# A change to a kernel

A Trainium2 kernel in raw Bass. Each change is traced through the code before it is run; then its result is given, and at the end why.

## The inputs

From the reference program:

~~~python
D_MODEL = 2048
BATCH = 1
SEQ = 256
DEPTH = 1
ATTN_WIDTH = D_MODEL // 2
ATTN_HEAD_DIM = 128
N_ATTN_HEADS = ATTN_WIDTH // ATTN_HEAD_DIM
SSM_WIDTH = D_MODEL - ATTN_WIDTH
SSM_HEAD_DIM = 64
N_SSM_HEADS = SSM_WIDTH // SSM_HEAD_DIM
N_SSM_GROUPS = 2
SSM_HEADS_PER_GROUP = N_SSM_HEADS // N_SSM_GROUPS
D_STATE = 128
SSM_CONV = 4
SSM_CHUNK = 256
SSM_CONV_CH = SSM_WIDTH + 2 * N_SSM_GROUPS * D_STATE
MOBA_BLOCK = 256
MOBA_TOPK = 3
MOBA_Q_CHUNK = 32
REL_BUCKETS = 32
REL_MAX_DIST = 128
FFN_DIM = 5632
FFN_CONV = 3
IN_COLS = 3 * ATTN_WIDTH + 2 * SSM_WIDTH + 2 * N_SSM_GROUPS * D_STATE + N_SSM_HEADS
EPS = 1e-6
D_MIX = D_MODEL
D_RWKV = D_MIX // 2
RWKV_HEAD = 64
RWKV_HEADS = D_RWKV // RWKV_HEAD
D_POOL = D_MIX - D_RWKV
POOL_WINDOWS = (2, 4, 8, 16)
N_POOL_GROUPS = len(POOL_WINDOWS)
POOL_GROUP = D_POOL // N_POOL_GROUPS
DECAY_LORA = max(32, int(round(1.8 * D_RWKV ** 0.5 / 32)) * 32)
AAA_LORA = max(32, int(round(1.8 * D_RWKV ** 0.5 / 32)) * 32)
def setup_inputs(seed=0):
    out = dict(first_inputs(seed))
    for name, value in second_inputs(seed + 1).items():
        if name != "x":
            out[name + "_2"] = value
    return out
def setup_inputs(seed=0):
    import zlib
    import numpy as np
    out = dict(_drawn_inputs(seed))
    spreads = {}
    factors = {'b_ada': 3.378,
     'norm_mix_g': 2.854,
     'attn_norm_g': 4.889,
     'conv_ssm_b': 8.0,
     'd_skip': 21.514,
     'ssm_norm_g': 4.38,
     'norm_ffn_g': 3.214,
     'conv_ffn_b': 8.0,
     'b_ada_2': 3.534,
     'w2_2': 2.808,
     'a0_2': 5.474,
     'ln_x_w_2': 5.15,
     'ln_x_b_2': 33.223,
     'pool_b_2': 21.428,
     'conv_b_2': 8.0,
     'pool_scale_2': 3.737,
     'norm2_g_2': 3.203}
    for name, (base, spread) in spreads.items():
        noise = np.random.default_rng([zlib.crc32(name.encode()), seed]).standard_normal(out[name].shape)
        drawn = base * np.exp(spread * noise) if base else spread * noise
        out[name] = jnp.asarray(drawn.astype(out[name].dtype))
    for name, factor in factors.items():
        out[name] = (out[name] * factor).astype(out[name].dtype)
    return out
~~~

## The kernel

This version passes the check below. Parts that the changes do not touch are left out, as marked.

~~~python
from contextlib import ExitStack
import numpy as np
import concourse.bass as bass
from concourse import mybir
F32 = mybir.dt.float32
F32R = mybir.dt.float32r
ALU = mybir.AluOpType
ACT = mybir.ActivationFunctionType
AX_X = mybir.AxisListType.X
P = 128
D = 2048
T = 256
KT = D // P
# ... lines 14 to 17 left out
EPS = 1e-6
# ... lines 19 to 30 left out
FFN_A, FFN_B = 12, 10
AHEAD = 4
UNIT = 2048
IN1, OUT1, UP1A, UP1B = 2, 10, 14, 26
C_LORA, C_POOL, C_RKV, OUT2, UP2A, UP2B = 36, 38, 42, 54, 70, 82
# ... lines 36 to 43 left out
U_DN1B = U_UP1B + 4 * FFN_B
U_LORA = U_DN1B + 2 * FFN_B
# ... lines 46 to 49 left out
U_DN2A = U_UP2A + 4 * FFN_A
U_UP2B = U_DN2A + 2 * FFN_A
U_DN2B = U_UP2B + 4 * FFN_B
# ... lines 53 to 56 left out
def slot_of(i, u0):
    return (u0 + i) % 4
SHIFT_M, SCALE_M, GATE_M, SHIFT_F, SCALE_F, GATE_F = (KT * i for i in range(6))
MODS = 6 * KT
# ... lines 61 to 109 left out
class Steps:
# ... lines 111 to 117 left out
    def link(self, ins):
        self.add(ins)
        self.settle()
def build_program(nc, a, out):
    with ExitStack() as ctx:
        def sem(name):
            return ctx.enter_context(nc.semaphore(name))
        def sb(stack, name, shape, dt=F32):
            return stack.enter_context(nc.sbuf_tensor(name, shape, dt))
        with ExitStack() as under:
            w_lo = sb(under, "w_lo", [P, 4, UNIT], F32R)
        w_raw = sb(ctx, "w_raw", [P, 4, UNIT])
        w_hi = sb(ctx, "w_hi", [P, 4, UNIT], F32R)
# ... lines 131 to 144 left out
        mod = sb(ctx, "mod", [P, 2 * MODS])
        gain = sb(ctx, "gain", [P, KT])
        half_shift = sb(ctx, "half_shift", [P, 1])
        ident = sb(ctx, "ident", [P, P])
        ones = sb(ctx, "ones", [P, P])
# ... lines 150 to 152 left out
        rstd = sb(ctx, "rstd", [P, 2, T])
# ... lines 154 to 156 left out
        ps = ctx.enter_context(nc.psum_tensor("ps", [P, 8, 512], F32))
        with ExitStack() as s:
            first_raw = sb(s, "first_raw", [P, 4, D])
        with ExitStack() as s:
            hid_hi = sb(s, "hid_hi", [P, 2 * FFN_A, T], F32R)
            hid_lo = sb(s, "hid_lo", [P, 2 * FFN_A, T], F32R)
            conv_y = sb(s, "conv_y", [P, 2, 4, T])
            silu_g = sb(s, "silu_g", [P, 2, T])
# ... lines 165 to 222 left out
        scratch = nc.dram_tensor("bias_rows", [HEADS, 384], F32, kind="Internal")
# ... lines 224 to 226 left out
        hi_ready, lo_ready = sem("hi_ready"), sem("lo_ready")
        units_used = sem("units_used")
# ... lines 229 to 232 left out
        sq_ready, sq_used, var_ready, root_ready, rstd_ready = (
            sem("sq_ready"), sem("sq_used"), sem("var_ready"), sem("root_ready"), sem("rstd_ready"))
        n_t, n_hi, n_lo = sem("n_t"), sem("n_hi"), sem("n_lo")
        x_ready = sem("x_normed")
        hid_tap, hid_silu, hid_prod, hid_hi_s, hid_lo_s = (
            sem("hid_tap"), sem("hid_silu"), sem("hid_prod"), sem("hid_hi_ready"), sem("hid_lo_ready"))
        down_evac = sem("down_evac")
# ... lines 240 to 244 left out
        def pcol(name, j=0, n=1, rows=P):
            return par[0:rows, PCOL[name] + j:PCOL[name] + j + n]
        def at(t3, j):
            return t3[:, bass.ds(j, 1), :].rearrange("p a t -> p (a t)")
        def col(t2, j):
            return t2[:, bass.ds(j, 1)]
        def pc(name, j):
            return par[:, bass.ds(PCOL[name] + j, 1)]
        made = {}
        def S(name):
# ... lines 255 to 265 stand in the diff
            return ps[:, b, a0:a1]
        def chunk_runs(eng, c0, c1, e0, body):
            n = (c1 - c0) // 2
            if n >= 2:
                with eng.Fori(0, n) as i:
                    body(i * 2 + c0, (e0 + c0) % 2)
# ... lines 272 to 275 left out
        def down_order(e_next):
            first = 8 * (e_next % 2)
            return [(first + j) % KT for j in range(KT)]
        block = ctx.enter_context(nc.Block())
        @block.sync
        def _(sp):
            def load_w(u, slot, first=False):
                if not first:
                    sp.wait_ge(units_used, u - 1)
                src = a["w_stream"][bass.ds(u, 1)].rearrange("a p n -> p (a n)")
                sp.dma_start(w_raw[:, slot], src).then_inc(w_loaded[slot], 16)
# ... lines 287 to 295 left out
            def load_first_ada(q):
                if q >= 4:
                    sp.wait_ge(ada_done, q - 3)
                src = a["ada_stream"][first_pair(q)]
                sp.dma_start(first_raw[:, q % 4], src).then_inc(first_loaded[q % 4], 16)
            sp.dma_start(ada_c[:], a["c"].partition_broadcast(P)).then_inc(c_in, 16)
            sp.dma_start(ones[:], a["consts"][:, CCOL["ones"]:CCOL["ones"] + P]).then_inc(con_in, 16)
# ... lines 303 to 322 left out
            for b in range(2):
# ... lines 324 to 327 left out
                src = bass.AP(tensor=scratch, offset=b * 4 * 384, ap=[[1, P], [384, 4], [1, T]])
                sp.dma_start(bias[b][:], src).then_inc(bias_in[b], 16)
            units(U_OUT1 + 4, U_LORA + 4)
            sp.wait_ge(x_ready, 16)
# ... lines 332 to 335 left out
            def load_lora_wa(i):
                src = a["lora_wa"][2 * i:2 * i + 2].rearrange("a p n -> p a n")
                sp.dma_start(lora_wa[:], src).then_inc(lora_wa_in, 16)
            def load_lora_g(i):
                src = a["lora_g"][2 * i:2 * i + 2].rearrange("a p k n -> p a k n")
                sp.dma_start(lora_g[:], src).then_inc(lora_g_in, 16)
# ... lines 342 to 367 left out
            for j in range(4):
                sp.wait_ge(x_ready, 16 + 4 * j + 4)
                sp.dma_start(out[:, 4 * j:4 * j + 4], x[:, 4 * j:4 * j + 4]).then_inc(stored, 16)
            sp.wait_ge(stored, 64)
        def ssm_head(pe, mm, h):
# ... lines 373 to 376 left out
            xs = slice(64 * h, 64 * h + 64)
# ... lines 378 to 402 left out
        def wkv_pe(pe, mm, pair, i):
# ... lines 404 to 529 left out
            for s, g, b in both:
                pe.wait_ge(S("u"), of(i, 4, 3, s))
                for k, src, n in ((0, u_tok[s], 0), (1, tok[s][:, 2], 2)):
                    for t in range(2):
                        for h, p in enumerate(HALVES):
                            for e, rows in enumerate(HALVES):
                                last = mm(ps[rows, b + h, T + t * 64:T + t * 64 + 64], src[p, t, rows],
                                          mats[s][p, 2 * e + t, n, :], start=k == 0 and t == 0, stop=k == 1 and t == 1,
                                          skip_group_check=True)
# ... lines 539 to 559 left out
        def _(pe):
            mm = nc.tensor.matmul
            pe.nop().then_inc(units_used, 2)
            def stat(s, tiles=None, b=0):
                if s:
                    pe.wait_ge(var_ready, s)
                for k in tiles or range(STATS[s]):
                    q = sq_base[s] + k
                    pe.wait_ge(sq_ready, q + 1)
                    mm(bank(b), ones[:], tmp[:, q % 4], start=k == 0, stop=k == STATS[s] - 1).then_inc(sq_used, 1)
            def three(o, hi, lo, r_hi, r_lo, first, last, **kw):
                mm(o, hi, r_hi, start=first, stop=False, **kw)
                mm(o, hi, r_lo, start=False, stop=False, **kw)
                return mm(o, lo, r_hi, start=False, stop=last, **kw)
            def chunk(u0, e0, n0, kind, n_all=UNITS, i0=0):
                def body(c, par_):
                    pe.wait_ge(act_evac, c + (e0 + 1))
                    pe.wait_ge(dve_evac, c + (e0 + 1))
                    for i in range(i0, 4):
                        pe.wait_ge(lo_ready, 4 * c + (u0 + i + 1))
                        pe.wait_ge(n_lo, min(n0 + (16 if kind == "tile" else 4 * i + 4), n_all))
                        w_h, w_l = w_hi[:, slot_of(i, u0)], w_lo[:, slot_of(i, u0)]
                        if kind == "tile":
                            for k in range(KT):
                                w = slice(k * P, k * P + P)
                                last = three(bank(4 * par_ + i), w_h[:, w], w_l[:, w], h_hi[:, k], h_lo[:, k],
                                             k == 0, k == KT - 1)
                        elif kind == "cols":
                            for kk in range(4):
                                k = 4 * i + kk
                                for j in range(4):
                                    w = slice(kk * 512 + j * P, kk * 512 + j * P + P)
                                    last = three(bank(4 * par_ + j), w_h[:, w], w_l[:, w], h_hi[:, k],
                                                 h_lo[:, k], k == 0, k == KT - 1)
                        else:
                            for kk in range(4):
                                k = 4 * i + kk
                                w = slice(kk * 512, kk * 512 + 512)
                                for j in range(2):
                                    o, t = ps[:, 4 * par_ + j, :], slice(j * P, j * P + P)
                                    mm(o, h_hi[:, k, t], w_h[:, w], start=k == 0, stop=False)
                                    mm(o, h_lo[:, k, t], w_h[:, w], start=False, stop=False)
# ... lines 602 to 608 stand in the diff
                    for i in range(4):
                        pe.wait_ge(hid_lo_s, 2 * b + (hc0 + i // 2 + 1))
                        pe.wait_ge(lo_ready, 4 * b + (u0 + i + 1))
                        w_h, w_l = w_hi[:, slot_of(i, u0)], w_lo[:, slot_of(i, u0)]
                        for j in range(16):
                            w = slice(j * P, j * P + P)
                            o = ps[:, j // 2, (j % 2) * T:(j % 2) * T + T]
                            last = three(o, w_h[:, w], w_l[:, w], at(hid_hi, 4 * b + i),
                                         at(hid_lo, 4 * b + i), first and i == 0 and j % 2 == 0, False,
# ... lines 618 to 625 stand in the diff
            def pair(u, n, k0, first, n0=None, ks=(0, 8)):
                if first and ks[0] == 0:
                    opens(n)
                pe.wait_ge(lo_ready, u + 1)
                w_h, w_l = w_hi[:, u % 4], w_lo[:, u % 4]
                for k in range(*ks):
                    if n0 is not None:
                        pe.wait_ge(n_lo, n0 + k + 1)
                    for j in range(2):
                        w = slice(k * 256 + j * P, k * 256 + j * P + P)
                        last = three(ps[:, n % 2, j * T:j * T + T], w_h[:, w], w_l[:, w], h_hi[:, k0 + k], h_lo[:, k0 + k],
                                     first and k == 0 and j == 0, False, skip_group_check=True)
                if ks[1] == 8:
                    last.then_inc(units_used, 1)
            def lora_tile(i):
                u = U_LORA + i
                pe.wait_ge(lo_ready, u + 1)
                w_h, w_l = w_hi[:, u % 4], w_lo[:, u % 4]
                o = ps[:, (C_LORA + i // 2) % 2, (i % 2) * T:(i % 2) * T + T]
                for k in range(KT):
                    if i == 0:
                        pe.wait_ge(n_lo, N_H2 + k + 1)
                    w = slice(k * P, k * P + P)
                    last = three(o, w_h[:, w], w_l[:, w], h_hi[:, k], h_lo[:, k], k == 0, k == KT - 1)
                last.then_inc(units_used, 1)
            pe.wait_ge(con_in, 16)
            stat(0)
            for k in range(KT):
                pe.wait_ge(n_lo, N_H1 + k + 1)
                pe.wait_ge(lo_ready, U_QK + k + 1)
                w_h, w_l = w_hi[:, k % 4], w_lo[:, k % 4]
# ... lines 657 to 660 left out
                last.then_inc(units_used, 1)
# ... lines 662 to 703 left out
            for b in range(2):
                pe.wait_ge(S("probs"), b + 1)
                for i in range(4):
                    for j, src in enumerate((256, 0, 128)):
                        last = nc.tensor.transpose(ps[:, 4 * b + i, j * P:j * P + P], logit[b][:, i, src:src + P], ident[:])
# ... lines 709 to 717 left out
            stat(3)
            chunk_runs(pe, 0, 4, OUT1, chunk(U_OUT1, OUT1, N_ATT, "cols", N_F1))
            stat(4)
            chunk_runs(pe, 0, FFN_A, UP1A, chunk(U_UP1A, UP1A, N_F1, "cols"))
            down(U_DN1A, 0, UP1B, 2 * FFN_A)
            pe.wait_ge(down_evac, 2)
# ... lines 724 to 732 stand in the diff
            opens(C_LORA + 1)
            lora_tile(2)
            for j in range(4):
                for h in range(2):
                    pair(U_POOL + 2 * j + h, C_POOL + j, 8 * h, h == 0)
            def rkv_first(n):
# ... lines 739 to 754 left out
            for i in range(HT // 2):
                wkv_pe(pe, mm, pair, i)
            for j in range(8):
                pair(U_OUT2 + 8 + j, OUT2 + 8 + j, 0, True, None if j else N_RWKV)
                if j >= 2:
                    stat(7, (2 * j - 4, 2 * j - 3), 7)
# ... lines 761 to 772 stand in the diff
            after = beside(i + 1)[0][0] if i < 3 else units[6]
            if i:
                hi_unit(units[1])
                evac(i, 2)
            for s, g, b in both:
                act.wait_ge(S("wk_free"), g + 1)
            for s, g, b in both:
                act.wait_ge(S("lora_mm"), g + 1)
                A(wk[s][:, 0], ps[:, b, 0:T], ACT.Sigmoid, bias=pcol("w0", g))
                A(wk[s][:, 2], ps[:, b + 1, 0:T], ACT.Sigmoid, bias=pcol("a0", g)).then_inc(S("gates"), 1)
            for s, g, b in both:
                act.wait_ge(S("kk"), g + 1)
                A(wtmp[s][:, 3], wk[s][:, 3], ACT.Square).then_inc(S("kk_sq"), 1)
            act.wait_ge(dve_evac, rkv_chunk(i, 2)[0] + 3)
            if i == 3:
                act.nop().then_inc(act_evac, 16)
# ... lines 789 to 797 left out
            for s, g, b in both:
                act.wait_ge(S("kk_floor"), g + 1)
                A(wtmp[s][:, 3], wtmp[s][:, 3], ACT.Ln, scale=float(2 ** LN_SHIFT)).then_inc(S("kk_ln"), 1)
            for s, g, b in both:
                act.wait_ge(S("kk_ln"), g + 1)
                A(wtmp[s][:, 3], wtmp[s][:, 3], ACT.Exp, scale=-0.5, bias=half_shift[:, 0:1]).then_inc(S("kk_rsqrt"), 1)
            for s, g, b in both:
# ... lines 805 to 807 left out
                A(wtmp[s][:, 0], wtmp[s][:, 0], ACT.Exp, scale=-EXPM05).then_inc(S("decay_exps"), 1)
# ... lines 809 to 832 left out
            if i == 2:
                act.wait_ge(n_t, N_RWKV + 4)
                act.wait_ge(units_used, U_OUT2 + 2)
# ... lines 836 to 839 left out
            for s, g, b in both:
                act.wait_ge(S("y_centred"), g + 1)
                A(wtmp[s][:, 0], wk[s][:, 0], ACT.Square).then_inc(S("y_sq"), 1)
            if i == 2:
                nc.scalar.copy(h_hi[:, 0:4], y_raw[:]).then_inc(n_hi, 4)
            for s, g, b in both:
                act.wait_ge(S("y_var"), g + 1)
                A(wtmp[s][:, 1], wtmp[s][:, 1], ACT.Ln).then_inc(S("y_ln"), 1)
            for s, g, b in both:
                act.wait_ge(S("y_ln"), g + 1)
                A(wtmp[s][:, 1], wtmp[s][:, 1], ACT.Exp, scale=-0.5).then_inc(S("y_rsqrt"), 1)
# ... lines 851 to 855 left out
        def _(act):
            A = nc.scalar.activation
            act.nop().then_inc(act_evac, 2)
            def hi(c, i, u0):
                if absent(c, i, u0):
                    return
                slot = slot_of(i, u0)
                act.wait_ge(w_loaded[slot], 16 * c + 16 * ((u0 + i) // 4 + 1))
                act.wait_ge(units_used, 4 * c + (u0 + i - 1))
                nc.scalar.copy(w_hi[:, slot], w_raw[:, slot]).then_inc(hi_ready, 1)
            def hi_unit(u):
                act.wait_ge(w_loaded[u % 4], 16 * (u // 4 + 1))
                if u >= 4:
                    act.wait_ge(units_used, u - 1)
# ... lines 870 to 880 stand in the diff
                    A(tmp[:, q % 4], src, ACT.Square).then_inc(sq_ready, 1)
            def root(s):
                act.wait_ge(var_ready, s + 1)
                A(rstd[:, s % 2], rstd[:, s % 2], ACT.Sqrt).then_inc(root_ready, 1)
            def norm(n0, dst, shifts):
                for k in range(len(shifts)):
                    act.wait_ge(n_t, n0 + k + 1)
                    A(h_hi[:, dst + k], tmp[:, (n0 + k) % 4], ACT.Identity, bias=shifts[k]).then_inc(n_hi, 1)
            def stream(u0, e0, c0, c1, evac, u_next):
# ... lines 890 to 900 left out
                hi(0, 0, u_next)
# ... lines 902 to 906 left out
            xs = [x[:, k] for k in range(KT)]
            zero = [pcol("zero")] * KT
            act.wait_ge(c_in, 16)
            A(ada_c[:], ada_c[:], ACT.Silu).then_inc(c_ready, 1)
# ... lines 911 to 915 left out
            for k in range(KT):
                act.wait_ge(n_t, N_H1 + k + 1)
                A(h_hi[:, k], tmp[:, k % 4], ACT.Identity, bias=mod[:, SHIFT_M + k:SHIFT_M + k + 1]).then_inc(n_hi, 1)
                if k:
                    hi_unit(U_QK + k + 1)
            act.wait_ge(units_used, U_QK + KT + 2)
# ... lines 922 to 924 left out
            def in1_evac(c, par_):
                chunk_done(c, U_IN1)
                if c == 0:
                    act.wait_ge(units_used, U_IN1 + 7)
                    act.nop().then_inc(act_evac, 1)
                elif c < 4:
                    for i in range(4):
                        j = 4 * (c - 1) + i
                        last = A(xbc[:, j], bank(4 * par_ + i), ACT.Identity, bias=pcol("ssm_cb", j),
                                 scale=pcol("ssm_cw", 4 * j + 3))
                    last.then_inc(act_evac, 1)
                elif c < 6:
                    j = 4 * (c - 4)
                    A(z_ssm[:, j:j + 4], ps[:, 4 * par_:4 * par_ + 4, 0:T], ACT.Silu).then_inc(act_evac, 1)
# ... lines 939 to 941 left out
            def in1_silu(c, par_):
                if 1 <= c < 4:
                    act.wait_ge(dve_evac, c + (IN1 + 3))
                    A(xbc[:, 4 * (c - 1):4 * c], xbc[:, 4 * (c - 1):4 * c], ACT.Silu).then_inc(S("xbc_silu"), 1)
            for c in range(1, 8):
# ... lines 947 to 952 left out
                if c == 3:
                    act.wait_ge(S("dt_in"), 1)
                    A(sp_w[:, 1], sp_w[:, 1], ACT.Exp).then_inc(S("dt_exp"), 1)
                    act.wait_ge(par_in, 16)
                    A(sp_w[:, 4, 0:1], pcol("a_log", rows=16), ACT.Exp).then_inc(S("dt_exp"), 1)
# ... lines 958 to 960 left out
            for h in range(SSM_HEADS):
                act.wait_ge(S("decay_diff"), h + 1)
                A(lm[:, h % 4], lm[:, h % 4], ACT.Exp).then_inc(S("decay"), 1)
# ... lines 964 to 969 left out
            for b in range(2):
                act.wait_ge(S("logits"), b + 1)
                A(logit[b][:], logit[b][:], ACT.Exp).then_inc(S("exps"), 1)
# ... lines 973 to 982 left out
            def skip_evac(u0):
                def f(c, par_):
                    act.nop().then_inc(act_evac, 1)
                return (f, none, none)
            def hidden(e0, u0, hc0, par_name):
                def taps(c, par_):
                    chunk_done(c, u0)
                    for i in range(4):
                        o = 16 * c + 4 * i + 16 * (hc0 % (FFN_A + FFN_B))
                        last = A(conv_y[:, par_, i], bank(4 * par_ + i), ACT.Identity, bias=pc(par_name, o + 3),
                                 scale=pc(par_name, o + 2))
                    last.then_inc(act_evac, 1)
                def silu(c, par_):
                    act.wait_ge(dve_evac, c + (e0 + 3))
                    A(silu_g[:], conv_y[:, par_, 0:2], ACT.Silu).then_inc(hid_silu, 1)
                def upper(c, par_):
                    act.wait_ge(hid_prod, c + (hc0 + 1))
                    nc.scalar.copy(hid_hi[:, bass.ds(2 * c, 2)], prod[:]).then_inc(hid_hi_s, 1)
                return (taps, silu, upper)
            def down(u0, n, u_next=None):
                hi(0, 2, u0)
                hi(0, 3, u0)
                with act.Fori(1, n // 4) as b:
                    for i in range(4):
                        hi(b, i, u0)
                if u_next is not None:
                    hi(0, 0, u_next)
                    hi(0, 1, u_next)
# ... lines 1011 to 1014 left out
            norm(N_F1, 0, [mod[:, SHIFT_F + k:SHIFT_F + k + 1] for k in range(KT)])
# ... lines 1016 to 1030 left out
            A(ada_c[:], ada_c[:], ACT.Silu).then_inc(c_ready, 1)
            chunk_runs(act, 9, 12, UP1A, up_body(UP1A, U_UP1A, ev))
            hi(0, 0, U_DN1A)
            for f in ev:
                f(11, (UP1A + 11) % 2)
            hi(0, 1, U_DN1A)
# ... lines 1037 to 1050 stand in the diff
                    dst, n = ((wa_in[:], P), (g_in[:, 0], P), (g_in[0:32, 1], 32))[i]
                    last = A(dst, ps[0:n, c % 2, (i % 2) * T:(i % 2) * T + T], ACT.Identity, scale=mu1[0:n, 24 + i:25 + i])
                last.then_inc(act_evac, 1)
            def pool_evac(j):
                g, c = 3 - j, C_POOL + j
                act.wait_ge(units_used, U_POOL + 2 * j + 4)
                nc.scalar.copy(u_pool[:, 2 * g:2 * g + 2].rearrange("p a t -> p (a t)"), ps[:, c % 2, :]).then_inc(act_evac, 1)
            def rkv_evac(i, n):
                c, u = rkv_chunk(i, n)
                act.wait_ge(units_used, u + 4)
                for s in range(2):
                    j = 8 * n + 2 * i + s
                    last = A(rkv_tile(i, n, s), ps[:, c % 2, s * T:s * T + T], ACT.Identity, scale=mu1[:, j:j + 1])
                last.then_inc(act_evac, 1)
            act.wait_ge(S("mu1"), 1)
            hi_unit(U_LORA + 2)
            hi_unit(U_POOL)
            lora_evac((0, 1), C_LORA)
            hi_unit(U_POOL + 1)
            lora_evac((2,), C_LORA + 1)
            hi_unit(U_POOL + 2)
            act.wait_ge(dve_evac, C_LORA + 4)
            A(wa_in[0:64, :], wa_in[0:64, :], ACT.Tanh).then_inc(S("lora_act"), 1)
            A(g_in[:, 0], g_in[:, 0], ACT.Sigmoid).then_inc(S("lora_act"), 1)
            A(g_in[0:32, 1], g_in[0:32, 1], ACT.Sigmoid).then_inc(S("lora_act"), 1)
# ... lines 1076 to 1086 left out
            for i in range(HT // 2):
                wkv_act(act, A, hi_unit, rkv_evac, i)
            for j in (7, 8, 9):
                hi_unit(U_OUT2 + j)
            for j in range(8):
                hi_unit(U_OUT2 + 10 + j)
                act.wait_ge(dve_evac, OUT2 + 8 + j + 3)
                for k in (2 * j, 2 * j + 1):
                    q = sq_base[7] + k
                    act.wait_ge(sq_used, q - 3)
                    A(tmp[:, q % 4], xs[k], ACT.Square).then_inc(sq_ready, 1)
            root(7)
            norm(N_F2, 0, [mod[:, MODS + SHIFT_F + k:MODS + SHIFT_F + k + 1] for k in range(KT)])
            stream(U_UP2A, UP2A, 0, FFN_A, hidden(UP2A, U_UP2A, FFN_A + FFN_B, "fcw2"), U_DN2A)
# ... lines 1101 to 1107 stand in the diff
            stt, ts, tt = V.scalar_tensor_tensor, V.tensor_scalar, V.tensor_tensor
            both = groups(i)
            units = [u[0] for u in beside(i)]
            after = beside(i + 1)[0][0] if i < 3 else units[6]
            LW, CS, RA, KK, KP, BT = ([wk[s][:, j] for s in range(2)] for j in range(6))
            BON = CS
# ... lines 1114 to 1120 left out
            for s, g, b in both:
                ts(KK[s], rkv_tile(i, 1, s), pcol("k_k", g), None, ALU.mult).then_inc(S("kk"), 1)
            if i:
                lo_unit(units[1])
# ... lines 1125 to 1134 left out
            for s, g, b in both:
                dve.wait_ge(S("kk_sum"), g + 1)
                ts(wtmp[s][:, 3], ps[:, b + 1, T:512], L2_FLOOR, None, ALU.max).then_inc(S("kk_floor"), 1)
# ... lines 1138 to 1240 left out
            for s, g, b in both:
                dve.wait_ge(S("y_sq_sum"), g + 1)
                ts(wtmp[s][:, 1], ps[:, b + 1, T:512], 1.0 / 64, GN_EPS, ALU.mult, ALU.add).then_inc(S("y_var"), 1)
# ... lines 1244 to 1253 left out
            for s, g, b in both:
                dve.wait_ge(S("g_mm"), g + 1)
                dst = y_raw[:, g] if i < 2 else wtmp[s][:, 2]
                tt(dst, wtmp[s][:, 2], ps[:, b + 2, 0:T], ALU.mult).then_inc(n_t, 1)
            for s, g, b in both:
# ... lines 1259 to 1263 left out
                dve.nop().then_inc(S("wk_free"), 1)
        @block.vector
        def _(dve):
            V = nc.vector
            stt, ts, tt = V.scalar_tensor_tensor, V.tensor_scalar, V.tensor_tensor
            steps = Steps(dve, dve_step)
            dve.nop().then_inc(dve_evac, 2)
            def lo(c, i, u0):
                if absent(c, i, u0):
                    return
                slot = slot_of(i, u0)
                dve.wait_ge(hi_ready, 4 * c + (u0 + i + 1))
                tt(w_lo[:, slot], w_raw[:, slot], w_hi[:, slot].bitcast(F32), ALU.subtract).then_inc(lo_ready, 1)
            def lo_unit(u):
                dve.wait_ge(hi_ready, u + 1)
                tt(w_lo[:, u % 4], w_raw[:, u % 4], w_hi[:, u % 4].bitcast(F32), ALU.subtract).then_inc(lo_ready, 1)
            def chunk_done(c, u0):
                dve.wait_ge(units_used, 4 * c + (u0 + 4 + 2))
# ... lines 1282 to 1284 left out
            def ada_sum(pair, rows):
                stt(out=rows, in0=rows, scalar=1.0, in1=ada_c[:], op0=ALU.mult, op1=ALU.mult,
                    accum_out=col(mod, pair)).then_inc(ada_done, 1)
# ... lines 1288 to 1290 left out
            def mod_bias(m0, n):
                dve.wait_ge(ada_done, m0 + n)
                steps.link(tt(mod[:, m0:m0 + n], mod[:, m0:m0 + n], pcol("b_ada", m0, n), ALU.add))
            def var(s, width, b=0):
                dve.wait_ge(sq_used, sq_base[s + 1])
                ts(rstd[:, s % 2], bank(b), 1.0 / width, EPS, ALU.mult, ALU.add).then_inc(var_ready, 1)
            def inverse(s):
# ... lines 1298 to 1309 stand in the diff
                            in1=h_hi[:, dst + k].bitcast(F32), op0=ALU.add, op1=ALU.subtract).then_inc(n_lo, 1)
            def gains_of(scale0, name):
                mod_bias(scale0 - KT, 2 * KT)
                steps.link(stt(out=gain[:], in0=mod[:, scale0:scale0 + KT], scalar=1.0, in1=pcol(name, 0, KT),
                               op0=ALU.add, op1=ALU.mult))
                return [gain[:, k:k + 1] for k in range(KT)]
            def finish(c, e0, evac, u_next):
                lo(0, 0, u_next)
                for f in evac:
                    f(c, (e0 + c) % 2)
                lo(0, 1, u_next)
            def stream(u0, e0, c0, c1, evac, p0, pairs, u_next=None):
# ... lines 1322 to 1324 left out
                for i in range(4):
                    if i >= 2:
                        lo(c0, i, u0)
                    some_ada(c0, i, c0 % 2)
                def body(c, par_):
                    lo(c, 0, u0)
# ... lines 1331 to 1352 left out
            xs = [x[:, k] for k in range(KT)]
# ... lines 1354 to 1380 left out
            dve.wait_ge(units_used, U_QK + KT + 2)
# ... lines 1382 to 1384 left out
            def in1_evac(c, par_):
# ... lines 1386 to 1404 left out
                elif c < 6:
                    dve.nop().then_inc(dve_evac, 1)
# ... lines 1407 to 1438 left out
            for c in range(8):
                for i in range(4):
# ... lines 1441 to 1444 left out
                    if c == 1 and i == 2:
                        dve.wait_ge(units_used, U_IN1 + 7)
                        dve.nop().then_inc(dve_evac, 1)
# ... lines 1448 to 1537 left out
            def add_to_x(u0, gate0):
                def f(c, par_):
                    chunk_done(c, u0)
                    for i in range(4):
                        last = stt(out=at(x, 4 * c + i), in0=bank(4 * par_ + i), scalar=col(mod, 4 * c + (gate0 + i)),
# ... lines 1543 to 1545 left out
            def hidden(e0, hc0, par_name):
                def taps(c, par_):
                    dve.wait_ge(act_evac, c + (e0 + 3))
                    for d in (1, 2):
                        for i in range(4):
                            o = 16 * c + 4 * i + 16 * (hc0 % (FFN_A + FFN_B))
                            last = stt(out=conv_y[:, par_, i, d:T], in0=ps[:, 4 * par_ + i, 0:T - d],
                                       scalar=pc(par_name, o + 2 - d), in1=conv_y[:, par_, i, d:T], op0=ALU.mult,
                                       op1=ALU.add)
                        if d == 1:
                            last.then_inc(hid_tap, 1)
                            dve.wait_ge(hid_tap, c + (hc0 + 1))
                    last.then_inc(dve_evac, 1)
                def product(c, par_):
                    dve.wait_ge(hid_silu, c + (hc0 + 1))
                    tt(prod[:], silu_g[:], conv_y[:, par_, 2:4], ALU.mult).then_inc(hid_prod, 1)
                def rest(c, par_):
                    dve.wait_ge(hid_hi_s, c + (hc0 + 1))
# ... lines 1564 to 1569 stand in the diff
                        if i >= first:
                            lo(b, i, u0)
                        for q in ada_after(pairs, i):
                            ada(pairs * b + (p0 + q), (p0 + q) % 2 if pairs == 2 else (pairs * b + p0 + q) % 2)
                body(0, 2)
                if pairs == 3:
                    for b in range(1, n // 4):
                        body(b, 0)
# ... lines 1578 to 1595 stand in the diff
            dve.wait_ge(dve_evac, UP1A + 2)
            var(4, D)
            inverse(4)
            norm(N_F1, 4, xs, gains_of(SCALE_F, "ffn_g"), [mod[:, SHIFT_F + k:SHIFT_F + k + 1] for k in range(KT)], 0)
            ev = hidden(UP1A, 0, "fcw")
            stream(U_UP1A, UP1A, 0, 8, ev, 80, 2)
            def up1a_body(c, par_, pairs=2):
                lo(c, 0, U_UP1A)
                lo(c, 1, U_UP1A)
                ev[0](c - 1, 1 - par_)
                lo(c, 2, U_UP1A)
# ... lines 1607 to 1609 left out
                lo(c, 3, U_UP1A)
                ev[2](c - 1, 1 - par_)
                if pairs:
                    ada(2 * c + (99 - 18), 1)
            up1a_body(8, (UP1A + 8) % 2, 0)
            dve.wait_ge(c_ready, 2)
            ada(MODS, 0)
            ada(MODS + 1, 1)
            chunk_runs(dve, 9, 12, UP1A, up1a_body)
# ... lines 1619 to 1641 stand in the diff
                dve.wait_ge(act_evac, c + 3)
                for i in tiles:
                    dst, n = ((wa_in, P), (g_in[:, 0], P), (g_in[:, 1], 32))[i]
                    last = stt(out=dst[0:n, 1:T], in0=ps[0:n, c % 2, (i % 2) * T:(i % 2) * T + T - 1],
                               scalar=pcol("mu_tail", i, rows=n), in1=dst[0:n, 1:T], op0=ALU.mult, op1=ALU.add)
                last.then_inc(dve_evac, 1)
            def pool_group(j):
                g, c = 3 - j, C_POOL + j
                dve.nop().then_inc(dve_evac, 1)
                dve.wait_ge(act_evac, c + 3)
                k = slice(2 * g, 2 * g + 2)
                src, dst = u_pool, pool_t
                for m in range(g + 1):
                    n = 1 << m
                    steps.add(tt(dst[:, k, n:T], src[:, k, n:T], src[:, k, 0:T - n], ALU.add))
                    steps.link(V.tensor_copy(dst[:, k, 0:n], src[:, k, 0:n]))
                    src, dst = dst, (pool_t2 if dst is pool_t else pool_t)
                steps.link(tt(dst[:, k], src[:, k], recip[:, g].unsqueeze(1).to_broadcast([P, 2, T]), ALU.mult))
                tt(u_pool[:, k], dst[:, k], u_pool[:, k], ALU.subtract).then_inc(S("pool_means"), 1)
            def rkv_evac(i, n):
                c, u = rkv_chunk(i, n)
                dve.wait_ge(act_evac, c + 3)
                for s in range(2):
                    dst = rkv_tile(i, n, s)
# ... lines 1666 to 1668 left out
            def add_half(j):
                dve.wait_ge(units_used, U_OUT2 + j + 3)
# ... lines 1671 to 1698 left out
            for n in range(3):
# ... lines 1700 to 1704 left out
                if n == 1:
                    dve.wait_ge(x_out, 16)
                    dve.wait_ge(S("pooled"), 1)
                    for k in range(HT):
                        ts(pool_raw[:, k], ps[:, 2 + k // 2, (k % 2) * T:(k % 2) * T + T], pcol("pool_b", k), pcol("pool_s", k),
# ... lines 1710 to 1712 left out
            dve.nop().then_inc(S("wk_free"), 2)
            steps.settle()
            for i in range(HT // 2):
                wkv_dve(dve, steps, lo_unit, rkv_evac, first_add, i)
            for j in (5, 6, 7):
                lo_unit(U_OUT2 + (7, 8, 9)[j - 5])
                add_half(j)
            for j in range(8):
                lo_unit(U_OUT2 + 10 + j)
                add_half(8 + j)
                if j < 6:
                    one_ada(WKV_ADA + j)
            var(7, D, 7)
            inverse(7)
            norm(N_F2, 7, xs, gains_of(MODS + SCALE_F, "ffn_g2"),
                 [mod[:, MODS + SHIFT_F + k:MODS + SHIFT_F + k + 1] for k in range(KT)], 0)
            ev = hidden(UP2A, FFN_A + FFN_B, "fcw2")
# ... lines 1730 to 1739 stand in the diff
                    op1=ALU.mult).then_inc(x_ready, 1)
        @block.gpsimd
        def _(pool):
            G = nc.gpsimd
            pool.wait_ge(relb_in, 16)
            G.memset(bias_row[:, 0:P - 1], NEG)
# ... lines 1746 to 1753 left out
            def load_ada(pair, slot):
                pool.wait_ge(ada_done, pair - 1)
                src = a["ada_stream"][bass.ds(pair, 1)].rearrange("a p n -> p (a n)")
                G.dma_start(ada_raw[:, slot], src).then_inc(ada_loaded[slot], 16)
            def load_adas(p0, p1):
                n = (p1 - p0) // 2
                with pool.Fori(0, n) as j:
# ... lines 1761 to 1765 left out
            pool.wait_ge(ada_done, MODS)
# ... lines 1767 to 1816 left out
    for name, w, b, order in (("fcw", "conv_ffn_w", "conv_ffn_b", g_first), ("fcw2", "conv_w_2", "conv_b_2", g_second)):
# ... lines 1818 to 1849 left out
~~~

## The check

Each version is built for the chip and then run in the instruction-level simulator with its race detector on. The run must end, and the outputs must be finite and agree with the reference within bounds. A version can fail by a data race, a semaphore race, a deadlock, NaN or inf, wrong values, a read of memory that it has not written, or a refusal by the build. The simulator fills memory that was never written with NaN and refuses most reads of bytes that still belong to an earlier tile.

## Change 1, to the kernel above

~~~diff
--- before.py
+++ after.py
@@ -255,11 +255,15 @@
             if name not in made:
                 made[name] = sem(name)
             return made[name]
-        STATS = [16, 4, 4, 8, 16, 16, 16, 16, 16]
+        STATS = [16, 4, 4, 8, 16, 0, 0, 16, 0]
         sq_base = [sum(STATS[:i]) for i in range(len(STATS) + 1)]
         N_H1, N_SSM, N_ATT, N_F1, N_H2, N_POOL, N_RWKV, N_F2 = 0, 16, 24, 32, 48, 64, 72, 80
         def first_pair(q):
             return (SHIFT_M, SCALE_M)[q % 2] + q // 2
+        def squares(k, n):
+            return conv_y[:].rearrange("p a b t -> p (a b t)")[:, 2 * T * (k % 4):2 * T * (k % 4) + n * T]
+        def square_sum(n):
+            return silu_g[:].rearrange("p a t -> p (a t)")[:, 0:n * T]
         def ada_after(pairs, i):
             return range(pairs - 4 + i, pairs - 3 + i) if 0 <= pairs - 4 + i < pairs else ()
         def bank(b, a0=0, a1=T):
@@ -602,7 +606,7 @@
                                     last = mm(o, h_hi[:, k, t], w_l[:, w], start=False, stop=k == KT - 1)
                         last.then_inc(units_used, 1)
                 return body
-            def down(u0, hc0, e_next, n):
+            def down(u0, hc0, e_next, n, name=None):
                 pe.wait_ge(act_evac, e_next + 2)
                 pe.wait_ge(dve_evac, e_next + 2)
                 def body(b, first=False):
@@ -618,8 +622,28 @@
                                          skip_group_check=True)
                         last.then_inc(units_used, 1)
                 body(0, True)
-                with pe.Fori(1, n // 4) as b:
+                with pe.Fori(1, n // 4 - (name is not None)) as b:
                     body(b)
+                if name is not None:
+                    b = n // 4 - 1
+                    pe.wait_ge(hid_lo_s, 2 * b + hc0 + 2)
+                    pe.wait_ge(lo_ready, 4 * b + u0 + 4)
+                    for j in down_order(e_next):
+                        w = slice(j * P, j * P + P)
+                        for i in range(4):
+                            w_h, w_l = w_hi[:, slot_of(i, u0)], w_lo[:, slot_of(i, u0)]
+                            last = three(ps[:, j // 2, (j % 2) * T:(j % 2) * T + T], w_h[:, w], w_l[:, w],
+                                         hid_hi[:, 4 * b + i], hid_lo[:, 4 * b + i], False, False, skip_group_check=True)
+                        last.then_inc(S(name + "_tile"), 1)
+                    pe.wait_ge(S(name + "_tile"), KT)
+                    pe.nop().then_inc(units_used, 4)
+            def sums(name, n):
+                pe.wait_ge(S(name + "_sum"), KT - 3)
+                mm(ps[:, 0, 0:n * T], ones[:], square_sum(n), start=True, stop=False)
+                for k in (KT - 2, KT - 1):
+                    pe.wait_ge(S(name + "_sq"), k + 1)
+                    last = mm(ps[:, 0, 0:n * T], ones[:], squares(k, n), start=False, stop=k == KT - 1)
+                last.then_inc(S(name + "_sums"), 1)
             def opens(n):
                 pe.wait_ge(act_evac, n + 1)
                 pe.wait_ge(dve_evac, n + 1)
@@ -724,9 +748,8 @@
             chunk_runs(pe, 0, 1, UP1B, chunk(U_UP1B, UP1B, N_F1, "cols"))
             pe.wait_ge(down_evac, 4)
             chunk_runs(pe, 1, FFN_B, UP1B, chunk(U_UP1B, UP1B, N_F1, "cols"))
-            down(U_DN1B, FFN_A, C_LORA, 2 * FFN_B)
-            stat(5)
-            stat(6)
+            down(U_DN1B, FFN_A, C_LORA, 2 * FFN_B, "mid")
+            sums("mid", 2)
             opens(C_LORA)
             lora_tile(0)
             lora_tile(1)
@@ -761,12 +784,12 @@
             stat(7, (12, 13, 14, 15), 7)
             chunk_runs(pe, 0, FFN_A, UP2A, chunk(U_UP2A, UP2A, N_F2, "cols"))
             down(U_DN2A, FFN_A + FFN_B, UP2B, 2 * FFN_A)
-            pe.wait_ge(down_evac, 10)
+            pe.wait_ge(down_evac, 6)
             chunk_runs(pe, 0, 1, UP2B, chunk(U_UP2B, UP2B, N_F2, "cols"))
-            pe.wait_ge(down_evac, 12)
+            pe.wait_ge(down_evac, 8)
             chunk_runs(pe, 1, FFN_B, UP2B, chunk(U_UP2B, UP2B, N_F2, "cols"))
-            down(U_DN2B, 2 * FFN_A + FFN_B, UP2B + FFN_B, 2 * FFN_B)
-            stat(8)
+            down(U_DN2B, 2 * FFN_A + FFN_B, UP2B + FFN_B, 2 * FFN_B, "end")
+            sums("end", 1)
         def wkv_act(act, A, hi_unit, evac, i):
             both = groups(i)
             units = [u[0] for u in beside(i)]
@@ -870,11 +893,9 @@
                 nc.scalar.copy(w_hi[:, u % 4], w_raw[:, u % 4]).then_inc(hi_ready, 1)
             def chunk_done(c, u0):
                 act.wait_ge(units_used, 4 * c + (u0 + 4 + 2))
-            def stat(s, tiles, dst_free, down_done=None):
+            def stat(s, tiles, dst_free):
                 act.wait_ge(n_lo, dst_free)
                 for k, src in enumerate(tiles):
-                    if down_done is not None and k % 4 == 0:
-                        act.wait_ge(down_evac, down_done + k // 4 + 1)
                     q = sq_base[s] + k
                     if q >= 4:
                         act.wait_ge(sq_used, q - 3)
@@ -1037,14 +1058,24 @@
             down(U_DN1A, 2 * FFN_A, U_UP1B)
             stream(U_UP1B, UP1B, 0, FFN_B, hidden(UP1B, U_UP1B, FFN_A, "fcw"), U_DN1B)
             down(U_DN1B, 2 * FFN_B)
+            def tile_squares(name, n, order):
+                for k, j in enumerate(order):
+                    act.wait_ge(S(name + "_out"), k + 1)
+                    if k >= 4:
+                        act.wait_ge(S(name + "_sum"), max(k - 4, 1))
+                    dst = squares(k, n)
+                    last = A(dst[:, 0:T], x[:, j], ACT.Square)
+                    if n == 2:
+                        last = A(dst[:, T:2 * T], x[:, j], ACT.Square, scale=pcol("final_g", j))
+                    last.then_inc(S(name + "_sq"), 1)
+            tile_squares("mid", 2, down_order(C_LORA))
+            root(5)
+            root(6)
             hi_unit(U_LORA)
+            shifts = [mod[:, MODS + SHIFT_M + k:MODS + SHIFT_M + k + 1] for k in range(KT)]
+            norm(N_H2, 0, shifts[0:4])
             hi_unit(U_LORA + 1)
-            stat(5, [x[:, k] for k in down_order(C_LORA)], N_F1 + 16, down_done=4)
-            root(5)
-            act.wait_ge(x_ready, 16)
-            stat(6, xs, N_F1 + 16)
-            root(6)
-            norm(N_H2, 0, [mod[:, MODS + SHIFT_M + k:MODS + SHIFT_M + k + 1] for k in range(KT)])
+            norm(N_H2 + 4, 4, shifts[4:KT])
             def lora_evac(tiles, c):
                 act.wait_ge(units_used, U_LORA + tiles[-1] + 3)
                 for i in tiles:
@@ -1101,7 +1132,7 @@
             down(U_DN2A, 2 * FFN_A, U_UP2B)
             stream(U_UP2B, UP2B, 0, FFN_B, hidden(UP2B, U_UP2B, 2 * FFN_A + FFN_B, "fcw2"), U_DN2B)
             down(U_DN2B, 2 * FFN_B)
-            stat(8, [x[:, k] for k in down_order(0)], N_F2 + 16, down_done=12)
+            tile_squares("end", 1, down_order(0))
             root(8)
         def wkv_dve(dve, steps, lo_unit, evac, add_half, i):
             V = nc.vector
@@ -1298,12 +1329,14 @@
                 dve.wait_ge(root_ready, s + 1)
                 V.reciprocal(rstd[:, s % 2], rstd[:, s % 2]).then_inc(rstd_ready, 1)
                 dve.wait_ge(rstd_ready, s + 1)
-            def norm(n0, s, src, gains, shifts, dst):
+            def norm(n0, s, src, gains, shifts, dst, lo_unit=None, unit=None):
                 for k0 in range(0, len(src), 4):
                     dve.wait_ge(n_lo, n0 + k0)
                     for k in range(k0, k0 + 4):
                         stt(out=tmp[:, (n0 + k) % 4], in0=src[k], scalar=gains[k], in1=rstd[:, s % 2], op0=ALU.mult,
                             op1=ALU.mult).then_inc(n_t, 1)
+                    if unit is not None and k0 == 0:
+                        lo_unit(unit)
                     for k in range(k0, k0 + 4):
                         dve.wait_ge(n_hi, n0 + k + 1)
                         stt(out=h_lo[:, dst + k], in0=tmp[:, (n0 + k) % 4], scalar=shifts[k],
@@ -1564,6 +1597,19 @@
                     tt(hid_lo[:, bass.ds(2 * c, 2)], prod[:], hid_hi[:, bass.ds(2 * c, 2)].bitcast(F32),
                        ALU.subtract).then_inc(hid_lo_s, 1)
                 return (taps, product, rest)
+            def down_by_tile(gate0, order, name, n):
+                def add_square(k):
+                    dve.wait_ge(S(name + "_sq"), k + 1)
+                    if k > 1:
+                        dve.wait_ge(S(name + "_sum"), k - 1)
+                    tt(square_sum(n), square_sum(n) if k > 1 else squares(0, n), squares(k, n), ALU.add).then_inc(S(name + "_sum"), 1)
+                for k, j in enumerate(order):
+                    dve.wait_ge(S(name + "_tile"), k // 2 * 2 + 2)
+                    stt(out=x[:, j], in0=ps[:, j // 2, (j % 2) * T:(j % 2) * T + T], scalar=mod[:, gate0 + j:gate0 + j + 1],
+                        in1=x[:, j], op0=ALU.mult, op1=ALU.add).then_inc(S(name + "_out"), 1)
+                    if k >= 3:
+                        add_square(k - 2)
+                dve.wait_ge(S(name + "_out"), KT)
             def down(u0, n, gate0, p0, pairs, e_next, done, u_next=None):
                 def body(b, first):
                     for i in range(4):
@@ -1578,18 +1624,17 @@
                 else:
                     with dve.Fori(1, n // 4) as b:
                         body(b, 0)
-                if u_next is not None:
-                    lo(0, 0, u_next)
-                if done % 8 == 4:
-                    mod_bias(gate0, KT)
+                if done is None:
+                    return
+                lo(0, 0, u_next)
+                mod_bias(gate0, KT)
                 dve.wait_ge(units_used, u0 + n + 2)
                 for k, j in enumerate(down_order(e_next)):
                     last = stt(out=x[:, j], in0=ps[:, j // 2, (j % 2) * T:(j % 2) * T + T], scalar=mod[:, gate0 + j:gate0 + j + 1],
                                in1=x[:, j], op0=ALU.mult, op1=ALU.add)
                     if k % 4 == 3:
                         last.then_inc(down_evac, 1)
-                if u_next is not None:
-                    lo(0, 1, u_next)
+                lo(0, 1, u_next)
                 dve.wait_ge(down_evac, done)
             mod_bias(GATE_M, KT)
             stream(U_OUT1, OUT1, 0, 4, add_to_x(U_OUT1, GATE_M), 64, 4, U_UP1A)
@@ -1619,23 +1664,28 @@
             finish(11, UP1A, ev, U_DN1A)
             down(U_DN1A, 2 * FFN_A, GATE_F, 104, 3, UP1B, 4, U_UP1B)
             stream(U_UP1B, UP1B, 0, FFN_B, hidden(UP1B, FFN_A, "fcw"), 122, 2, U_DN1B)
-            down(U_DN1B, 2 * FFN_B, GATE_F, 142, 3, C_LORA, 8)
-            lo_unit(U_LORA)
-            lo_unit(U_LORA + 1)
-            var(5, D)
-            inverse(5)
-            for k in range(KT):
-                stt(out=x[:, k], in0=x[:, k], scalar=pcol("final_g", k), in1=rstd[:, 1], op0=ALU.mult,
-                    op1=ALU.mult).then_inc(x_ready, 1)
-            dve.wait_ge(x_ready, 16)
+            down(U_DN1B, 2 * FFN_B, GATE_F, 142, 3, C_LORA, None)
+            gains = gains_of(MODS + SCALE_M, "mix_g2")
+            steps.link(tt(gain[:], gain[:], pcol("final_g", 0, KT), ALU.mult))
             steps.link(ts(mu1[:], pcol("mu", 0, 27), -1.0, 1.0, ALU.mult, ALU.add))
             dve.nop().then_inc(S("mu1"), 1)
             steps.add(ts(ka1[:], pcol("k_a", 0, HT), -1.0, 1.0, ALU.mult, ALU.add))
             steps.add(V.memset(half_shift[:], 0.5 * LN_SHIFT * LN2))
-            var(6, D)
+            down_by_tile(GATE_F, down_order(C_LORA), "mid", 2)
+            dve.wait_ge(S("mid_sums"), 1)
+            steps.link(ts(rstd[:, 1], ps[:, 0, 0:T], EPS / D, EPS * EPS, ALU.mult, ALU.add))
+            stt(out=rstd[:, 1], in0=ps[:, 0, T:512], scalar=1.0 / D, in1=rstd[:, 1], op0=ALU.mult,
+                op1=ALU.add).then_inc(var_ready, 1)
+            ts(rstd[:, 0], ps[:, 0, 0:T], 1.0 / D, EPS, ALU.mult, ALU.add).then_inc(var_ready, 1)
+            inverse(5)
+            shifts = [mod[:, MODS + SHIFT_M + k:MODS + SHIFT_M + k + 1] for k in range(KT)]
+            norm(N_H2, 5, xs[0:4], gains[0:4], shifts[0:4], 0, lo_unit, U_LORA)
+            norm(N_H2 + 4, 5, xs[4:KT], gains[4:KT], shifts[4:KT], 4)
+            lo_unit(U_LORA + 1)
             inverse(6)
-            norm(N_H2, 6, xs, gains_of(MODS + SCALE_M, "mix_g2"),
-                 [mod[:, MODS + SHIFT_M + k:MODS + SHIFT_M + k + 1] for k in range(KT)], 0)
+            for k in range(KT):
+                stt(out=x[:, k], in0=x[:, k], scalar=pcol("final_g", k), in1=rstd[:, 0], op0=ALU.mult,
+                    op1=ALU.mult).then_inc(x_ready, 1)
             def one_ada(pair):
                 ada(pair, pair % 2)
             def lora_evac(tiles, c):
@@ -1730,10 +1780,12 @@
             stream(U_UP2A, UP2A, 0, 8, ev, 176, 2)
             chunk_runs(dve, 8, 12, UP2A, plain_body(U_UP2A, ev))
             finish(11, UP2A, ev, U_DN2A)
-            down(U_DN2A, 2 * FFN_A, MODS + GATE_F, 0, 0, UP2B, 12, U_UP2B)
+            down(U_DN2A, 2 * FFN_A, MODS + GATE_F, 0, 0, UP2B, 8, U_UP2B)
             stream(U_UP2B, UP2B, 0, FFN_B, hidden(UP2B, 2 * FFN_A + FFN_B, "fcw2"), 0, 0, U_DN2B)
-            down(U_DN2B, 2 * FFN_B, MODS + GATE_F, 0, 0, 0, 16)
-            var(8, D)
+            down(U_DN2B, 2 * FFN_B, MODS + GATE_F, 0, 0, 0, None)
+            down_by_tile(MODS + GATE_F, down_order(0), "end", 1)
+            dve.wait_ge(S("end_sums"), 1)
+            ts(rstd[:, 0], bank(0), 1.0 / D, EPS, ALU.mult, ALU.add).then_inc(var_ready, 1)
             inverse(8)
             for k in range(KT):
                 stt(out=x[:, k], in0=x[:, k], scalar=pcol("final_g2", k), in1=rstd[:, 0], op0=ALU.mult,
~~~

### Trace

1. Hunks, in order.
 - STATS entries 5, 6 and 8 become 0; `squares` views `conv_y`, `square_sum` views `silu_g`.
 - PE `down` gains a tile-major last block (`_tile`, `units_used` +4), and `sums` writes PSUM bank 0.
 - PE: `stat(5)`, `stat(6)`, `stat(8)` become `sums`; the `down_evac` waits 10, 12 become 6, 8.
 - ACT `stat` loses `down_done`; `tile_squares` is added; `norm` is split 4 + 12 around `hi_unit(U_LORA + 1)`.
 - DVE `norm` may call `lo_unit`; `down_by_tile` is new; `down` returns when `done is None`.
 - DVE middle: `gain`, `mu1`, `ka1`, `half_shift` written earlier, one sum pass gives both `rstd` halves, x scaled last. The tail changes likewise.

2. Do the square counters still agree? `sq_base` becomes 0, 16, 20, 24, 32, 48, 48, 48, 64, 64. Stat 7 has q = 48..63. Stats 0 to 4 give 48 increments, so PE's `sq_ready, q + 1` starts at 49. `var(7)` waits `sq_used` 64 = `sq_base[8]`. Slot q % 4 is unchanged. Counts agree.

3. `var_ready`: five from 0 to 4, then two explicit middle ones (6, 7), `var(7)` 8, the tail 9. Roots 5, 6, 7, 8 wait 6, 7, 8, 9. PE's stat 7 waits 7. `root(5)` touches `rstd[:, 1]`, written by the `stt` that brings 6; `root(6)` touches `rstd[:, 0]`, written by the `ts` that brings 7. Indices match.

4. Last down block, n = 20: `pe.Fori(1, 4)`, then b = 4. It waits `hid_lo_s` 2*4 + hc0 + 2 and `lo_ready` 16 + u0 + 4, the values for i = 3 in the loop body. It reads `hid_hi[:, 16..19]`, with start False, so it accumulates on `body(0, True)`. Could holding `units_used` back until the end stall the producers? ACT's `hi(4, 3, u0)` waits u0 + 18; units through u0 + 15 bring exactly that. Loading U_LORA needs U_LORA - 1 and waits for the nop, which needs none of that load. No cycle there.

5. Can the nop's +4 fire before the matmuls finish? The Trainium skill's PSUM page warns that a nop's increment is no completion signal. Here `pe.wait_ge(S(name + "_tile"), KT)` precedes it, and all 16 increments hang on matmuls. The wait makes it one.

6. Does PE write a bank while DVE reads it? `down_order` for 36 and 92, and DVE's 0, starts at 0. DVE at k waits `_tile` k//2*2+2: k = 0 waits 2, k = 7 waits 8, k = 15 waits 16. Both tiles of bank k//2 are then complete. PE returns only to bank 0, in `sums`, after `_sum` 13; DVE's 13th add waited `_sq` 14, hence `_out` 14, so bank 0 was read long before. Banks stay apart.

7. DVE runs `add_square(k - 2)` for k = 3..15: adds 1 to 13. Add 1 is square 0 + square 1; add 13 takes square 13. PE adds squares 14 and 15 from slots 2 and 3. All 16 are counted once, and `KT - 3` = 13 is reached.

8. Slot reuse in `conv_y`: square 4 overwrites square 0 after `_sum` 1; square 5 overwrites 1 after 1; square 6 overwrites 2 after 2; square 15 overwrites 11 after 11. Deadlock? DVE's add at k needs `_sq` k - 1, ACT needs only `_out` k - 1 and `_sum` at most k - 6. Both are already available.

9. Are `conv_y` and `silu_g` free when reused? ACT waits `_out`, given by DVE after its last `product`; `silu_g` is first written after `_sq` 2. Sizes: 8T and 2T, views reach 2T*3 + 2T = 8T. With n = 2 ACT writes two halves, and `last` carries the increment on the later instruction of the FIFO engine. In bounds and ordered.

10. Arithmetic: with V1 = mean x² and V2 = mean (g x)², the second norm of g x / sqrt(V1 + eps) equals g x / sqrt(V2 + eps V1 + eps²). `EPS / D`, `EPS * EPS` and the `stt` with `1.0 / D` form exactly that. `gain` is multiplied by `final_g` under `steps.link`, and the gain views read the new values. ACT's scale is `final_g` before Square. x is still unscaled in both `norm` calls. The values match.

11. Middle order: ACT does roots 5 and 6, `hi_unit(U_LORA)`, four norms, `hi_unit(U_LORA + 1)`, twelve norms. DVE issues both variances before `inverse(5)`, so root 6 does not wait on later DVE work. DVE's `lo_unit(U_LORA)` needs the hi that ACT makes before the norms. `hi_unit(U_LORA + 1)` needs `units_used` U_LORA; the nop gave U_LORA + 2. No cycle.

12. Can `lora_tile(0)`, also bank 0, overrun DVE's reading of the sums? `pe.wait_ge(n_lo, N_H2 + k + 1)` needs 49, which follows both variance reads. That closes it.

13. Removed waits: `dve.wait_ge(x_ready, 16)` and ACT's. Norm's DVE reads of x finish before x is scaled, since each waits `n_hi` after `n_t`. DVE's later use of x comes after `dve.wait_ge(x_out, 16)`; SP's `wait_ge(x_ready, 16)` is printed, the store itself is left out. Reuse of the hidden region by SP loads behind that wait also follows `mid_sums`.

14. `down_evac`: four in DN1A, four in DN2A; PE waits 2, 4, 6, 8, DVE 4 and 8. `mod_bias` runs once per gate, in those calls. The other `down` calls return before either. Consistent.

15. `mu1` and `ka1` are now written while PE still reads `hid_hi` and `hid_lo`. Their declarations are left out, so an overlap can be neither shown nor excluded; `half_shift` and `gain` are allocated on `ctx`, so they last the whole program.

16. Tail: n = 1, sums in `ps[:, 0, 0:T]`, then `bank(0)` read after `end_sums`; x is rewritten only after that, so ACT's reads are done. Operands: at most one PSUM input per DVE instruction, and a 512-column fp32 output fills one bank.

17. No fault was found in the printed lines. The riskiest access is `sums` overwriting bank 0 and reading reused `conv_y` slots; `pe.wait_ge(S(name + "_sum"), KT - 3)` with the `_sq` waits closes it. Left open is only the unseen placement of `mu1` and `ka1`. The forecast is that the version passes.

Verdict before the run: it passes the check (chance of passing: 77 in 100).

### Result

The version passed the check. It also gave the right result on a Trainium2 chip.

## Why change 1 passed

A near version failed with a data race:

~~~text
PsumBankConflict: PSUM bank conflict (core 0): DVE READ(ps) and the earlier PE WRITE(ps) both use PSUM bank 0, partitions 0-31, and nothing orders them: the earlier instruction is PE instruction #9080 and engine DVE is only synchronized with PE instructions through #9068.
Prior Instruction I-5062 :  PE Matmult out=[dt.float32@ps_set+256:[[4096, 128], [1, 256]]] in=[dt.float32r@hid_hi_set+4864:[[6144, 128], [1, 256]], dt.float32r@w_lo_set+128:[[8192, 128], [1, 128]]] start_tensor_calc=False stop_tensor_calc=False tile_size=(128, 128) tile_position=(0, 0)  update:S[mid_tile]++1
[cut]
~~~

From that version to this one:

~~~diff
--- before.py
+++ after.py
@@ -1605,5 +1605,5 @@
                     tt(square_sum(n), square_sum(n) if k > 1 else squares(0, n), squares(k, n), ALU.add).then_inc(S(name + "_sum"), 1)
                 for k, j in enumerate(order):
-                    dve.wait_ge(S(name + "_tile"), k + 1)
+                    dve.wait_ge(S(name + "_tile"), k // 2 * 2 + 2)
                     stt(out=x[:, j], in0=ps[:, j // 2, (j % 2) * T:(j % 2) * T + T], scalar=mod[:, gate0 + j:gate0 + j + 1],
                         in1=x[:, j], op0=ALU.mult, op1=ALU.add).then_inc(S(name + "_out"), 1)
~~~

In the last down block, two x tiles share each PSUM bank: `ps[:, j // 2, (j % 2) * T:(j % 2) * T + T]`. PE finishes tile 0, then writes tile 1 into bank 0's other half, while DVE starts adding finished tiles to `x`. That is the easiest place to break.

The near version waited `k + 1`. At k = 0 DVE waits `_tile` 1 and reads bank 0. The message's PE write is at `ps_set+256`, with `w_lo_set+128` and `hid_hi_set+4864`: 4864 = 19 * 256, so j = 1 and row 19 = 4 * 4 + 3, the closing matmul of tile 1, which updates `mid_tile`. DVE is synchronized through #9068; 9080 - 9068 = 12 = 4 * 3 matmuls, exactly one tile. The message does not print the DVE instruction; it is likely the k = 0 `stt`.

This version waits `k // 2 * 2 + 2`: 2 for k = 0 and 1, 16 for k = 14 and 15, so both halves of the bank are complete before it is read.

The rule is in the message and the Trainium skill's PSUM page: a TensorE write and a VectorE read collide by bank and quadrant, even at disjoint columns. The near version on a chip: not run.

The trace in hindsight. The forecast was right. Step 6 decided it: it checked that both tiles of bank `k//2` are complete, with waits 2, 8 and 16 for k = 0, 7 and 15, which recount correctly.

Step 8 has one false bound: "`_sum` at most k - 6". The code has `max(k - 4, 1)`, so for square k - 2 the wait is max(k - 6, 1). At k = 6 that is 1, not 0. DVE has already issued adds 1 to 3, so the conclusion stands.

Step 13's list of removed waits is short: ACT's `down_evac` waits and the `n_lo` wait inside the old `stat` also went with the removed calls.

Step 15 rested on left-out declarations of `mu1` and `ka1`; the passing race detector found no race there, and the chip run was right.

To carry over. When a change lets VectorE read PSUM tiles while TensorE is still writing others, count how many tiles share a bank and check that the wait covers the last TensorE write to that whole bank, not just the tile being read.
